# A change to a kernel

A Trainium2 kernel in raw Bass for eight cores. Each change is traced through the code before it is run; then its result is given, and at the end why.

## The reference

~~~python
import math
import jax, jax.numpy as jnp
from jax import lax
import numpy as np
D_MODEL = 1024
BATCH = 8
SEQ = 2048
DEPTH = 2
CHUNK = 64
N_MIXERS = 2
N_A = (DEPTH + 1) // 2
N_B = DEPTH // 2
GMLP_BLOCK = 128
D_GATE = 2 * D_MODEL
A_GROUPS = 8
A_GROUP_DIM = D_GATE // A_GROUPS
CONV_WIDTH = 3
D_FF = 4 * D_MODEL
LN_EPS = 1e-5
DEEPNORM_ALPHA = (2.0 * DEPTH) ** 0.25
DEEPNORM_BETA = (8.0 * DEPTH) ** -0.25
kernel_name = "hybrid_sgu_shortconv_deepnorm_trunk"
def layer_norm(x, g, b):
    xf = x.astype(jnp.float32)
    mu = jnp.mean(xf, axis=-1, keepdims=True)
    var = jnp.mean(jnp.square(xf - mu), axis=-1, keepdims=True)
    y = (xf - mu) * lax.rsqrt(var + LN_EPS) * g.astype(jnp.float32) + b.astype(jnp.float32)
    return y.astype(x.dtype)
def spatial_gating_mixer(x, w_in, b_in, v_g, v_b, w_s, b_s, w_out, b_out):
    bsz, seq, _ = x.shape
    h = jax.nn.gelu(x @ w_in + b_in, approximate=False)
    u, v = h[..., :D_GATE], h[..., D_GATE:]
    v = layer_norm(v, v_g, v_b)
    v = v.reshape(bsz, seq // GMLP_BLOCK, GMLP_BLOCK, A_GROUPS, A_GROUP_DIM)
    chunk_id = jnp.arange(GMLP_BLOCK) // CHUNK
    mask = chunk_id[:, None] >= chunk_id[None, :]
    w = jnp.where(mask[None], w_s, jnp.zeros_like(w_s))
    v = jnp.einsum('gts,bnsgc->bntgc', w, v) + b_s.T[None, None, :, :, None]
    y = u * v.reshape(bsz, seq, D_GATE)
    return y @ w_out + b_out
def short_conv_mixer(x, w_in, conv_w, w_out):
    bch = x @ w_in
    b_gate = bch[..., :D_MODEL]
    c_gate = bch[..., D_MODEL:2 * D_MODEL]
    h = bch[..., 2 * D_MODEL:]
    h = c_gate * h
    h = lax.conv_general_dilated(
        h, conv_w[:, None, :].astype(h.dtype),
        window_strides=(1,), padding=[(CONV_WIDTH - 1, 0)],
        dimension_numbers=('NWC', 'WIO', 'NWC'),
        feature_group_count=D_MODEL)
    return (b_gate * h) @ w_out
def squared_relu_mlp(x, w1, w2):
    return jnp.square(jax.nn.relu(x @ w1)) @ w2
def setup_inputs(seed: int = 0) -> dict:
    key = jax.random.key(seed)
    ks = jax.random.split(key, 20)
    f32 = jnp.float32
    nrm = lambda k, shape, scale: jax.random.normal(k, shape, f32) * scale
    x = jax.random.normal(ks[0], (BATCH, SEQ, D_MODEL), f32)
    ln_g = 1.0 + nrm(ks[1], (DEPTH, 2, D_MODEL), 0.02)
    ln_b = nrm(ks[2], (DEPTH, 2, D_MODEL), 0.02)
    a_w_in = nrm(ks[3], (N_A, D_MODEL, 2 * D_GATE), D_MODEL ** -0.5)
    a_b_in = nrm(ks[4], (N_A, 2 * D_GATE), 0.02)
    a_v_g = 1.0 + nrm(ks[5], (N_A, D_GATE), 0.02)
    a_v_b = nrm(ks[6], (N_A, D_GATE), 0.02)
    a_w_s = nrm(ks[7], (N_A, A_GROUPS, GMLP_BLOCK, GMLP_BLOCK), GMLP_BLOCK ** -0.5)
    a_b_s = 1.0 + nrm(ks[8], (N_A, A_GROUPS, GMLP_BLOCK), 0.02)
    a_w_out = nrm(ks[9], (N_A, D_GATE, D_MODEL), DEEPNORM_BETA * D_GATE ** -0.5)
    a_b_out = nrm(ks[10], (N_A, D_MODEL), 0.02)
    b_w_in = nrm(ks[11], (N_B, D_MODEL, 3 * D_MODEL), D_MODEL ** -0.5)
    b_conv = nrm(ks[12], (N_B, CONV_WIDTH, D_MODEL), CONV_WIDTH ** -0.5)
    b_w_out = nrm(ks[13], (N_B, D_MODEL, D_MODEL), DEEPNORM_BETA * D_MODEL ** -0.5)
    mlp_w1 = nrm(ks[14], (DEPTH, D_MODEL, D_FF), D_MODEL ** -0.5)
    mlp_w2 = nrm(ks[15], (DEPTH, D_FF, D_MODEL), DEEPNORM_BETA * D_FF ** -0.5)
    return {"x": x, "ln_g": ln_g, "ln_b": ln_b,
            "a_w_in": a_w_in, "a_b_in": a_b_in, "a_v_g": a_v_g, "a_v_b": a_v_b,
            "a_w_s": a_w_s, "a_b_s": a_b_s, "a_w_out": a_w_out, "a_b_out": a_b_out,
            "b_w_in": b_w_in, "b_conv": b_conv, "b_w_out": b_w_out,
            "mlp_w1": mlp_w1, "mlp_w2": mlp_w2}
def reference(x, ln_g, ln_b, a_w_in, a_b_in, a_v_g, a_v_b, a_w_s, a_b_s, a_w_out,
              a_b_out, b_w_in, b_conv, b_w_out, mlp_w1, mlp_w2):
    alpha = jnp.asarray(DEEPNORM_ALPHA, x.dtype)
    for i in range(DEPTH):
        j = i // N_MIXERS
        if i % N_MIXERS == 0:
            mix = spatial_gating_mixer(x, a_w_in[j], a_b_in[j], a_v_g[j], a_v_b[j],
                                       a_w_s[j], a_b_s[j], a_w_out[j], a_b_out[j])
        else:
            mix = short_conv_mixer(x, b_w_in[j], b_conv[j], b_w_out[j])
        x = layer_norm(alpha * x + mix, ln_g[i, 0], ln_b[i, 0])
        x = layer_norm(alpha * x + squared_relu_mlp(x, mlp_w1[i], mlp_w2[i]),
                       ln_g[i, 1], ln_b[i, 1])
    return x
~~~

## The kernel

This version passes the check below. Parts that the changes do not touch are left out, as marked.

~~~python
from contextlib import ExitStack
import numpy as np
import concourse.bass as bass
import concourse.mybir as mybir
from concourse.bass_utils import run_bass_kernel_spmd
F32 = mybir.dt.float32
BF16 = mybir.dt.bfloat16
AF = mybir.ActivationFunctionType
ALU = mybir.AluOpType
D = 1024
SEQ = 2048
NB = 8
TH = 1024
NT = TH // 128
ALPHA = float((2.0 * 2) ** 0.25)
EPS = 1e-5
ENGINES = ("pe", "act", "dve", "pool", "sp")
GEMM = 0.2165
# ... lines 19 to 34 left out
        self.fn, cost, _ = alts[eng]
        self.held = False
        self.is_dma = is_dma
        self.stream = stream
        self.cost = cost
        self.xfer = xfer
        self.table = table
# ... lines 42 to 47 left out
class Prog:
# ... lines 49 to 54 left out
        self.bank_busy = {}
    def add(self, eng, fn, reads=(), writes=(), is_dma=False, stream=None, cost=0.2, xfer=0.0, table=None, lock=None):
        if lock is None:
            lock = eng == "pool" and not is_dma
        return self.record({eng: (fn, cost, lock)}, reads, writes, is_dma, stream, xfer, table)
    def either(self, alts, reads=(), writes=()):
# ... lines 61 to 89 left out
        for s_, _ in op.deps:
# ... lines 91 to 99 left out
    def schedule(self):
# ... lines 101 to 129 left out
        table = None
        left = len(self.ops)
        self.order = []
        while left:
# ... lines 134 to 178 left out
            if e == "act" and op.table is not None and op.table != table:
                c += 1.3
                table = op.table
# ... lines 182 to 233 left out
    def finalize(self):
        self.schedule()
        known = {e: {} for e in ENGINES}
        for op in self.order:
# ... lines 238 to 249 left out
            for k, (v, src) in sorted(need.items(), key=lambda kv: -kv[1][1].fin):
# ... lines 251 to 256 left out
                if k[0] == "dma":
                    op.waits.append(("dma", src.stream, v))
                else:
                    src.signal = True
                    op.waits.append(("eng", src, None))
# ... lines 262 to 269 left out
    def emit_engine(self, name, eng, sem_eng, sem_dma):
        for op in self.eng_ops[name]:
# ... lines 272 to 276 left out
            ins = op.fn(eng)
            if op.is_dma:
                ins.then_inc(sem_dma[op.stream], 16)
            elif op.signal:
                ins.then_inc(sem_eng[name], 1)
# ... lines 282 to 288 left out
def prepare_weights(inp):
# ... lines 290 to 296 left out
    wsm = np.concatenate([_fblocks(a_w_in[:, :2048]), _fblocks(b_w_in[:, :1024]), _fblocks(w1[0]), _fblocks(w1[1])], axis=0)
# ... lines 298 to 301 left out
    for cb in range(2):
        big.append(_tblock(a_w_out, 0, 2048, cb * 512))
    for l in range(2):
        for fh in range(2):
            for cb in range(2):
                big.append(_tblock(w2[l], fh * 2048, 2048, cb * 512))
    big.append(np.concatenate([_tblock(b_w_out, 0, 1024, 0), _tblock(b_w_out, 0, 1024, 512)], axis=1))
    for i in (1, 2):
        big.append(np.concatenate([_tblock(b_w_in, 0, 1024, i * 1024), _tblock(b_w_in, 0, 1024, i * 1024 + 512)], axis=1))
    wbig = np.ascontiguousarray(np.stack(big, axis=0))
# ... lines 312 to 320 left out
    rows = np.zeros((12, 1024), np.float32)
    ln_g = f(inp["ln_g"]); ln_b = f(inp["ln_b"])
    for l in range(2):
        for s in range(2):
            rows[l * 2 + s] = ln_g[l, s]
            rows[4 + l * 2 + s] = ln_b[l, s]
    rows[8] = f(inp["a_b_out"])[0]
    rows[9:11] = b_in[2048:].reshape(2, 1024)
    rows[11] = f(inp["a_b_s"])[0].reshape(1024)
    wsT = np.ascontiguousarray(f(inp["a_w_s"])[0].transpose(2, 0, 1).reshape(128, 1024))
    return {"wsm": wsm, "wbig": wbig, "cols": cols, "rows": rows, "wsT": wsT}
# ... lines 332 to 338 stand in the diff
M_DMA = (0, 1, 2, 3, 4, 5, 6, 7)
KEEP_O = 3
# ... lines 341 to 347 stand in the diff
def B_(i):
    return [("B", i, 0), ("B", i, 1)]
def X_(tt):
    return [("xres", tt, 0), ("xres", tt, 1)]
def build_nc(layers=(0, 1)):
    nc = bass.Bass("TRN2", target_bir_lowering=False)
    x_d = nc.dram_tensor("x", [SEQ, D], F32, kind="ExternalInput")
    wsm_d = nc.dram_tensor("wsm", [88, 128, 1024], F32, kind="ExternalInput")
    wbig_d = nc.dram_tensor("wbig", [15, 128, 8192], F32, kind="ExternalInput")
    cols_d = nc.dram_tensor("cols", [128, NCOLS], F32, kind="ExternalInput")
    rows_d = nc.dram_tensor("rows", [12, 1024], F32, kind="ExternalInput")
    wsT_d = nc.dram_tensor("wsT", [128, 1024], F32, kind="ExternalInput")
    out_d = nc.dram_tensor("out", [SEQ, D], F32, kind="ExternalOutput")
    x_ap = x_d.ap()
    out_ap = out_d.ap()
    wsm_ap = wsm_d.ap()
    wbig_ap = wbig_d.ap()
    def row_bc(r0, n, parts=128):
        return bass.AP(rows_d, r0, [[0, parts], [1, n]])
    es = ExitStack()
    with es:
        def sb(name, shape, dt):
            return es.enter_context(nc.sbuf_tensor(name, shape, dt))
        xres = sb("xres", [128, NT, D], F32)
        xT = sb("xT", [128, 8, TH], BF16)
        H = sb("H", [128, 16, TH], BF16)
        wbig = [sb(f"wbig{i}", [128, 16, 512], BF16) for i in range(4)]
        wsm = [sb(f"wsm{i}", [128, 8, 128], BF16) for i in range(NSM)]
        scrA = sb("scrA", [128, 2052], F32)
        scrB = [sb(f"scrB{i}", [128, 1024], F32) for i in range(2)]
        t1 = [sb(f"t1_{i}", [128, 512], F32) for i in range(2)]
        xball = sb("xball", [128, 3 * D], BF16)
        xb = ([xball[:, i * D:(i + 1) * D] for i in range(3)]
              + [scrB[i].bitcast(BF16)[:, j * D:(j + 1) * D] for i in range(2) for j in range(2)])
        xb_keys = [("xb", i) for i in range(3)] + [("B", i, j) for i in range(2) for j in range(2)]
        lnc = sb("lnc", [128, 2, D], F32)
# ... lines 384 to 387 left out
        ident = sb("ident", [128, 128], BF16)
        cols = sb("cols_sb", [128, NCOLS], F32)
        convst = sb("convst", [128, 8, 2], F32)
        st = [sb(f"st{i}", [128, 4, 6], F32) for i in range(2)]
        mv = [sb(f"mv{i}", [128, 2], F32) for i in range(2)]
        rs = [sb(f"rs{i}", [128, 1], F32) for i in range(2)]
        nm = [sb(f"nm{i}", [128, 1], F32) for i in range(2)]
        mhalf = sb("mhalf", [128, 1], F32)
        sel = sb("sel", [128, 1], F32)
        psum = [es.enter_context(nc.psum_tensor(f"ps{i}", [128, 512], F32)) for i in range(8)]
        vn = ([xres[:, i, :].bitcast(BF16) for i in range(4)] + [s_.bitcast(BF16)[:] for s_ in scrB]
              + [xres[:, 4 + i, :].bitcast(BF16) for i in range(2)])
        vn_keys = [X_(i) for i in range(4)] + [B_(0), B_(1), X_(4), X_(5)]
        vraw = [scrA[:, 0:2048], xres[:, 6:8, :].rearrange("p a b -> p (a b)")]
        vraw_keys = [[A_(q * 512, (q + 1) * 512) for q in range(4)], [[("xres", 6 + q // 2, q % 2)] for q in range(4)]]
# ... lines 403 to 409 stand in the diff
            assert not P.bank_busy.get(b, False)
            return b
        def use_sm(blk):
            slot = state["sm"] % NSM
            state["sm"] += 1
            P.add("pool", lambda e: e.dma_start(out=wsm[slot][:].rearrange("p a b -> p (a b)"), in_=wsm_ap[blk]),
                  writes=[("ws", slot)], is_dma=True, stream=("ws", slot), cost=0.55, xfer=0.52)
            return slot
        def use_big(blk):
            slot = state["big"] % 4
            state["big"] += 1
            for q in range(4):
                P.add("pool", lambda e, q=q: e.dma_start(
                    out=wbig[slot][:, 4 * q:4 * q + 4, :].rearrange("p a b -> p (a b)"),
                    in_=wbig_ap[blk][:, q * 2048:(q + 1) * 2048]),
                    writes=[("wb", slot, q)], is_dma=True, stream=("wb", slot, q), cost=0.55, xfer=1.05)
            return slot
        def load_x(h, tt, queue="sp"):
            r0 = (h * NT + tt) * 128
            P.add(queue, lambda e: e.dma_start(out=xres[:, tt, :], in_=x_ap[r0:r0 + 128, :]),
                  writes=X_(tt), is_dma=True, stream=("xr", tt, queue), cost=0.7, xfer=0.52)
        xb_plan = []
        def next_xb():
            if xb_plan:
                return xb_plan.pop(0)
            xs = state["xb"] % 3
            state["xb"] += 1
            return xs
        def cast_x(h, tt):
            xs = next_xb()
            assert all(x_ != xs for x_, _ in pend_T)
            if h == 1:
                r0 = (NT + tt) * 128
                P.add("pool", lambda e: e.dma_start(out=xb[xs], in_=x_ap[r0:r0 + 128, :]),
                      writes=[xb_keys[xs]], is_dma=True, stream=("xbl", xs), cost=0.55, xfer=0.52)
            else:
                P.add("dve", lambda e: e.tensor_copy(xb[xs], xres[:, tt, :]),
                      reads=X_(tt), writes=[xb_keys[xs]], cost=0.82)
            if h == 1 and tt in X_DMA:
                dma_T(xs, tt)
            else:
                pend_T.append((xs, tt))
        def dma_T(xs, tt):
            P.add("sp", lambda e: e.dma_start_transpose(out=xT[:, :, tt * 128:(tt + 1) * 128], in_=xb[xs]),
                  reads=[xb_keys[xs]], writes=[("xT", tt, 0), ("xT", tt, 1)], is_dma=True, stream=("xt", xs),
                  cost=0.7, xfer=0.8)
        def load_row(dst, key, r0, stream):
            P.add("sp", lambda e: e.dma_start(out=dst, in_=row_bc(r0, 1024)), writes=key, is_dma=True,
                  stream=stream, cost=0.4, xfer=0.8)
# ... lines 459 to 480 stand in the diff
            s = state["stat"] % 2
            state["stat"] += 1
            for i in range(2):
                P.add("dve", lambda e, i=i: e.bn_stats(st[s][:, i, :], z[:, i * 512:(i + 1) * 512]), reads=[zk[i]],
                      writes=[("st", s, i)], cost=0.65)
            P.add("dve", lambda e: e.bn_aggr(mv[s][:], st[s][:, 0:2, :]), reads=[("st", s, 0), ("st", s, 1)],
                  writes=[("mv", s)], cost=0.21)
            P.add("act", lambda e: e.activation(out=rs[s][:], in_=mv[s][:, 1:2], func=AF.Sqrt, bias=EPS),
                  reads=[("mv", s)], writes=[("rs", s)], cost=0.2, table="sqrt")
            P.add("dve", lambda e: e.reciprocal(rs[s][:], rs[s][:]), reads=[("rs", s)], writes=[("rs", s)], cost=0.17)
            out, ok = z, zk
            if mode == "final":
                o = state["ost"] % 2
                state["ost"] += 1
                out, ok = scrB[o][:], B_(o)
            P.add("dve", lambda e: e.scalar_tensor_tensor(out=z, in0=z, scalar=mv[s][:, 0:1], in1=lnc[:, 0, :],
                                                           op0=ALU.subtract, op1=ALU.mult),
                  reads=zk + [("mv", s), "lnc_g"], writes=zk, cost=1.22)
            P.add("dve", lambda e: e.scalar_tensor_tensor(out=out, in0=z, scalar=rs[s][:], in1=lnc[:, 1, :],
                                                           op0=ALU.mult, op1=ALU.add),
                  reads=zk + [("rs", s), "lnc_b"], writes=ok, cost=1.22)
            if mode == "final":
                r0 = (h * NT + tt) * 128
                P.add("sp", lambda e: e.dma_start(out=out_ap[r0:r0 + 128, :], in_=out), reads=ok, is_dma=True,
                      stream=("out", o), cost=0.4, xfer=0.52)
            else:
                xs = next_xb()
                assert all(x_ != xs for x_, _ in pend_T)
                P.either([("act", lambda e: e.activation(out=xb[xs], in_=z, func=AF.Copy), 1.06, False),
                          ("dve", lambda e: e.tensor_copy(xb[xs], z), 0.7, True)],
                         reads=zk, writes=[xb_keys[xs]])
                if on_pe:
# ... lines 513 to 518 stand in the diff
                _, bs, dc = slot
                e0, c0 = (dc // 4) * 8, (dc % 4) * 128
                w = [wbig[bs][:, e0 + kc, c0:c0 + 128] for kc in range(8)]
                wk = [("wb", bs, e0 // 4), ("wb", bs, e0 // 4 + 1)]
            else:
                w = [wsm[slot][:, kc, :] for kc in range(8)]
                wk = [("ws", slot)]
            def mm(e):
                ins = None
                for kc in range(8):
                    ins = e.matmul(psum[bk][:], w[kc], xT[:, kc, tb * 512:(tb + 1) * 512],
                                   start=(kc == 0), stop=(kc == 7))
                return ins
            P.add("pe", mm, reads=wk + [("xT", tb * 4 + i, q) for i in range(4) for q in range(2)],
                  writes=[("ps", bk)], cost=8 * GEMM)
            return bk
        todo = []
        def bias_banks():
            bks = [next_bank() for _ in range(4)]
            def mm(e):
                ins = None
                for q in range(4):
                    ins = e.matmul(psum[bks[q]][:], ones_bf[32 * q:32 * q + 32, :], bhl[32 * q:32 * q + 32, :],
                                   start=True, stop=False)
                return ins
            P.add("pe", mm, reads=["bhl", "ones"], writes=[("ps", b) for b in bks], cost=0.35)
            return bks
        def gemm_T(tt, slot, ent0, nk, src, src_keys, opened=None, between=None):
            bk = next_bank() if opened is None else opened
            for g in range(0, nk, 8):
                def mm(e, g=g):
                    ins = None
                    for kc in range(g, min(g + 8, nk)):
                        ins = e.matmul(psum[bk][:], src[:, kc, tt * 128:(tt + 1) * 128],
                                       wbig[slot][:, ent0 + kc, :],
                                       start=(kc == 0 and opened is None), stop=(kc == nk - 1))
                    return ins
                rd = [("wb", slot, q) for q in range((ent0 + g) // 4, (ent0 + g + 7) // 4 + 1)]
                rd += src_keys(g, min(g + 8, nk))
                P.add("pe", mm, reads=rd, writes=[("ps", bk)], cost=8 * GEMM)
                if between is not None:
                    for _ in range(between[g // 8]):
                        if todo:
                            fn, args = todo.pop(0)
                            fn(*args)
            return bk
        def h_keys(tt):
            return lambda a, b: [("H", kc, tt) for kc in range(a, b)]
        def x_keys(tt):
            return lambda a, b: [("xT", tt, 0), ("xT", tt, 1)]
        def f_groups(n, g0):
            out = [list(range(g0))]
            while out[-1][-1] < n - 1:
# ... lines 572 to 590 stand in the diff
              cost=0.4, xfer=0.04)
        for tt in range(4, NT):
            load_x(0, tt, "pool")
        P.add("dve", lambda e: e.memset(t1[0][:, 0:128], 1.0), writes=[("t1", 0)])
        P.add("pool", lambda e: e.affine_select(out=t1[0][:, 0:128], in_=t1[0][:, 0:128], pattern=[[-1, 128]],
                                                compare_op=ALU.is_equal, fill=0.0, base=0, channel_multiplier=1),
              reads=[("t1", 0)], writes=[("t1", 0)], cost=0.3)
        P.add("dve", lambda e: e.tensor_copy(ident[:], t1[0][:, 0:128]), reads=[("t1", 0)], writes=["ident"])
        P.add("dve", lambda e: e.tensor_copy(sel[:], t1[0][:, 0:1]), reads=[("t1", 0)], writes=["sel"], cost=0.1)
        for q in range(1, 4):
            P.add("dve", lambda e, q=q: e.tensor_tensor(sel[:], sel[:], t1[0][:, 32 * q:32 * q + 1], op=ALU.add),
# ... lines 602 to 604 left out
        def init_layer0():
            P.add("pool", lambda e: e.dma_start(out=wsT[:].rearrange("p a b -> p (a b)"), in_=wsT_d.ap()),
                  writes=["wsT"], is_dma=True, stream="c1", cost=0.7, xfer=0.52)
            P.add("dve", lambda e: e.memset(wsT[64:128, :, 0:64], 0.0), reads=["wsT"], writes=["wsT"], cost=0.5)
            load_row(lnc[:, 1, :], ["lnc_b"], 11 * 1024, "lncb")
# ... lines 610 to 612 left out
            for q in range(4):
                P.add("sp", lambda e, q=q: e.dma_start(out=scrA[32 * q:32 * q + 2, 0:512],
# ... lines 615 to 620 left out
            P.add("dve", lambda e: e.tensor_tensor(row, row, hi, op=ALU.subtract),
                  reads=B_(1) + bq, writes=ak, cost=0.7)
            P.add("dve", lambda e: e.tensor_tensor(hi, hi, row, op=ALU.subtract), reads=ak, writes=B_(1), cost=0.7)
            P.add("dve", lambda e: e.scalar_tensor_tensor(out=bhl[:], in0=hi, scalar=sel[:], in1=row,
                                                          op0=ALU.mult, op1=ALU.add),
                  reads=B_(1) + ak + ["sel"], writes=["bhl"], cost=0.75)
        def init_bias2(g0):
            bk = next_bank()
            def mm(e):
                ins = None
                for i in range(4):
                    ins = e.matmul(psum[bk][:, i * 128:(i + 1) * 128], ones_bf[:], wsT[:, g0 + i, :],
                                   start=True, stop=True)
                return ins
            P.add("pe", mm, reads=["ones", "wsT"], writes=[("ps", bk)], cost=0.24)
            for i in range(4):
                g = g0 + i
                for c in (2 * g, 2 * g + 1):
                    P.add("dve", lambda e, g=g, i=i, c=c: e.scalar_tensor_tensor(
                        out=bias2[:, c, :], in0=psum[bk][:, i * 128:(i + 1) * 128], scalar=cols[:, 32 + c:33 + c],
                        in1=lnc[:, 1, g * 128:(g + 1) * 128], op0=ALU.mult, op1=ALU.add),
                        reads=[("ps", bk), "cols", "lnc_b"], writes=[("bias2", c)], cost=0.35)
# ... lines 643 to 654 stand in the diff
                            out=H[:, fc, tb * 512:(tb + 1) * 512], in_=psum[bk][:], func=AF.Gelu,
# ... lines 656 to 662 stand in the diff
                    os_ = (use_big(BIG_BASE["a_out"]), use_big(BIG_BASE["a_out"] + 1))
                    def v_cb(tt, cb, bank):
                        r, rk = vraw[tt % 2], vraw_keys[tt % 2]
                        bk = gemm_T(tt, vs[cb // 2], (cb % 2) * 8, 8, xT, x_keys(tt), opened=bank)
                        P.add("act", lambda e: e.activation(
                            out=r[:, cb * 512:(cb + 1) * 512], in_=psum[bk][:], func=AF.Gelu),
                            reads=[("ps", bk)], writes=rk[cb], cost=0.6, table="gelu")
                    def v_stat(tt):
                        r, rk = vraw[tt % 2], vraw_keys[tt % 2]
                        s = state["stat"] % 2
                        state["stat"] += 1
                        for q in range(4):
                            P.add("dve", lambda e, q=q: e.bn_stats(st[s][:, q, :], r[:, q * 512:(q + 1) * 512]),
                                  reads=rk[q], writes=[("st", s, q)], cost=0.62)
                        P.add("dve", lambda e: e.bn_aggr(mv[s][:], st[s][:]), reads=[("st", s, q) for q in range(4)],
                              writes=[("mv", s)], cost=0.27)
                        P.add("dve", lambda e: e.tensor_scalar(rs[s][:], mv[s][:, 1:2], EPS, None, op0=ALU.add),
                              reads=[("mv", s)], writes=[("rs", s)], cost=0.17)
                        P.add("pool", lambda e: e.tensor_tensor(rs[s][:], rs[s][:], mhalf[:], op=ALU.pow),
                              reads=[("rs", s), "mhalf"], writes=[("rs", s)], cost=0.7)
                        P.add("act", lambda e: e.activation(out=nm[s][:], in_=mv[s][:, 0:1], func=AF.Copy, scale=-1.0),
                              reads=[("mv", s)], writes=[("nm", s)], cost=0.2)
                        P.add("act", lambda e: e.activation(out=nm[s][:], in_=nm[s][:], func=AF.Identity,
                                                            scale=rs[s][:]),
                              reads=[("nm", s), ("rs", s)], writes=[("nm", s)], cost=0.2)
                        return s
                    def v_norm(tt, s):
                        r, rk = vraw[tt % 2], vraw_keys[tt % 2]
                        P.either([("dve", lambda e: e.tensor_scalar(vn[tt], r, mv[s][:, 0:1], rs[s][:],
                                                                    op0=ALU.subtract, op1=ALU.mult), 1.35, True),
                                  ("act", lambda e: e.activation(out=vn[tt], in_=r, func=AF.Identity, scale=rs[s][:],
                                                                 bias=nm[s][:]), 2.1, False)],
                                 reads=sum(rk, []) + [("mv", s), ("rs", s), ("nm", s)], writes=vn_keys[tt])
                    def sgu(t0, n, c):
                        bk = next_bank()
                        w = n * 128
                        def mm(e):
                            ins = None
                            for i in range(n):
                                ins = e.matmul(psum[bk][:, i * 128:(i + 1) * 128],
                                               vn[t0 + i][:, c * 128:(c + 1) * 128],
                                               wsT[:, c // 2, :], start=True, stop=True)
                            return ins
# ... lines 706 to 741 left out
                    for tt in range(NT):
                        bks = bias_banks()
# ... lines 744 to 780 left out
                else:
# ... lines 782 to 784 left out
                    def f_dc(dc, tb):
# ... lines 786 to 808 left out
                        P.add("act", lambda e: e.activation(
                            out=scrB[1][:, cs * 512:(cs + 1) * 512], in_=scrA[:, lo:lo + 512], func=AF.Identity,
                            scale=cols[:, 48 + 16 + dc:48 + 17 + dc]),
                            reads=A_(lo, lo + 512) + ["cols"], writes=[("B", 1, cs)], cost=0.72)
                        for k in (1, 0):
                            P.add("dve", lambda e, k=k: e.scalar_tensor_tensor(
                                out=scrB[1][:, cs * 512:(cs + 1) * 512],
                                in0=scrA[:, lo - 2 + k:lo - 2 + k + 512],
                                scalar=cols[:, 48 + k * 8 + dc:48 + k * 8 + dc + 1],
                                in1=scrB[1][:, cs * 512:(cs + 1) * 512],
                                op0=ALU.mult, op1=ALU.add),
                                reads=A_(lo - 2 + k, lo - 2 + k + 512) + ["cols", ("B", 1, cs)],
                                writes=[("B", 1, cs)], cost=0.75)
                        P.add("dve", lambda e: e.tensor_tensor(
                            H[:, dc, tb * 512:(tb + 1) * 512], psum[bb_][:],
                            scrB[1][:, cs * 512:(cs + 1) * 512], op=ALU.mult),
                            reads=[("ps", bb_), ("B", 1, cs)],
                            writes=[("H", dc, tb * 4 + i) for i in range(4)], cost=0.69)
                    def t_b(tt, mode):
                        for cb in range(2):
                            bk = gemm_T(tt, bo, cb * 8, 8, H, h_keys(tt))
                            P.add("dve", lambda e, tt=tt, cb=cb, bk=bk: e.scalar_tensor_tensor(
                                out=xres[:, tt, cb * 512:(cb + 1) * 512], in0=xres[:, tt, cb * 512:(cb + 1) * 512],
                                scalar=ALPHA, in1=psum[bk][:], op0=ALU.mult, op1=ALU.add),
                                reads=[("ps", bk), ("xres", tt, cb)], writes=[("xres", tt, cb)], cost=0.69)
                        emit_ln(h, tt, mode, tt not in B_DMA)
                        flush_T(keep=2)
                    for tb in range(2):
                        for dc in range(8):
                            f_dc(dc, tb)
                            if tb == 0:
                                if pend_T:
# ... lines 841 to 849 stand in the diff
                        state["t1"] += 1
                        tk = [("t1", ts), ("t1h", ts)]
                        P.add("act", lambda e: e.activation(out=t1[ts][:], in_=psum[bk][:], func=AF.Relu),
                              reads=[("ps", bk)], writes=tk, cost=0.6)
                        hk = [("H", fc, tb * 4 + i) for i in range(4)]
                        hs = H[:, fc, tb * 512:(tb + 1) * 512]
# ... lines 856 to 865 stand in the diff
                                P.add("dve", lambda e, tt=tt, sl=sl, bk=bk: e.scalar_tensor_tensor(
                                    out=xres[:, tt, sl], in0=xres[:, tt, sl],
                                    scalar=ALPHA, in1=psum[bk][:], op0=ALU.mult, op1=ALU.add),
                                    reads=[("ps", bk), ("xres", tt, cb)], writes=[("xres", tt, cb)], cost=0.69)
                            else:
                                P.add("dve", lambda e, tt=tt, sl=sl, bk=bk: e.tensor_tensor(
# ... lines 872 to 878 stand in the diff
        flush_T()
        P.finalize()
        streams = list(P.dma_streams.keys())
        sem_eng = {e: es.enter_context(nc.semaphore(f"s_{e}")) for e in ENGINES}
        sem_dma = {s_: es.enter_context(nc.semaphore("d_" + "_".join(str(t) for t in (s_ if isinstance(s_, tuple) else (s_,)))))
                   for s_ in streams}
        block = es.enter_context(nc.Block())
        @block.tensor
        def _(e):
            P.emit_engine("pe", e, sem_eng, sem_dma)
        @block.scalar
        def _(e):
            P.emit_engine("act", e, sem_eng, sem_dma)
        @block.vector
        def _(e):
            P.emit_engine("dve", e, sem_eng, sem_dma)
        @block.gpsimd
        def _(e):
            P.emit_engine("pool", e, sem_eng, sem_dma)
        @block.sync
        def _(e):
            P.emit_engine("sp", e, sem_eng, sem_dma)
# ... lines 901 to 928 left out
~~~

## The check

Each version is built for the chip and then run in the instruction-level simulator with its race detector on. The run must end, and the outputs must be finite and agree with the reference within bounds. A version can fail by a data race, a semaphore race, a deadlock, NaN or inf, wrong values, a read of memory that it has not written, or a refusal by the build. The simulator fills memory that was never written with NaN and refuses most reads of bytes that still belong to an earlier tile. The race detector takes semaphore waits and drains, with what follows from them, as order. Queue order serves between TensorE's matmuls and transposes, except in the row-tile case below; on another engine it does not order a compute instruction's write after an earlier compute instruction's read, whatever the distance. It also counts as data races, when nothing orders them, two engines on one PSUM bank and 32-partition quadrant, reads included; two matmuls from different row tiles of one tiling mode into one bank and quadrant; and two Pool instructions in which different Q7 cores both read or both write the same 16 partitions, the cores being counted from each operand's start partition. A wait on an engine's compute instruction covers its earlier compute instructions. Most reads of SBUF or PSUM bytes last written under another tensor's name are refused, padding included.

## Change 1, to the kernel above

~~~diff
--- before.py
+++ after.py
@@ -332,7 +332,7 @@
 SM_BASE = {"a_u": 0, "b_in": 16, "w1_0": 24, "w1_1": 56}
 BIG_BASE = {"a_v": 0, "a_out": 2, "w2_0": 4, "w2_1": 8, "b_out": 12, "b_in_c": 13, "b_in_h": 14}
 NCOLS = 73
-NSM = 7
+NSM = 8
 O_DMA = (0, 1, 2, 3, 4, 5)
 X_DMA = (0, 1, 2, 3, 4, 5, 6, 7)
 B_DMA = (0, 1, 2)
@@ -341,7 +341,8 @@
 GROUPS = ((0, 2), (2, 2), (4, 2), (6, 2))
 V_SPREAD = ((0, 0, 0, 0), (0, 0, 0, 0), (0, 0, 0, 2), (2, 2, 2, 2), (2, 2, 2, 2), (2, 2, 2, 2), (2, 2, 2, 2), (2, 2, 2, 2))
 SPREAD = ((2, 2), (2, 2), (1, 2), (1, 2), (1, 2), (1, 2), (2, 1), (0, 0))
-G0 = 7
+G0 = 8
+G_START = 7
 A_ATOMS = [0, 2, 512, 514, 1024, 1026, 1028, 1536, 1540, 2048, 2052]
 def A_(lo, hi):
     return [("A", a) for a, b in zip(A_ATOMS, A_ATOMS[1:]) if a < hi and b > lo]
@@ -403,7 +404,6 @@
         P = Prog()
         state = {"bank": 0, "sm": 0, "big": 0, "t1": 0, "xb": 0, "stat": 0, "ost": 0, "t1s": 0, "csb": 0}
         pend_T = []
-        todo_x = []
         def next_bank():
             b = state["bank"] % 8
             state["bank"] += 1
@@ -459,22 +459,23 @@
         def load_ln_consts(idx):
             load_row(lnc[:, 0, :], ["lnc_g"], idx * 1024, "lncg")
             load_row(lnc[:, 1, :], ["lnc_b"], (4 + idx) * 1024, "lncb")
+        def do_T(xs, tt, bks):
+            def tr(e):
+                ins = None
+                for c in range(8):
+                    ins = e.matmul(psum[bks[c // 4]][:, (c % 4) * 128:(c % 4 + 1) * 128],
+                                   xb[xs][:, c * 128:(c + 1) * 128], ident[:], start=True, stop=True)
+                return ins
+            P.add("pe", tr, reads=[xb_keys[xs], "ident"], writes=[("ps", bks[0]), ("ps", bks[1])], cost=0.5)
+            for q in range(2):
+                P.add("act", lambda e, q=q: e.activation(
+                    out=xT[:, 4 * q:4 * q + 4, tt * 128:(tt + 1) * 128],
+                    in_=psum[bks[q]][:].rearrange("p (c t) -> p c t", c=4), func=AF.Copy),
+                    reads=[("ps", bks[q])], writes=[("xT", tt, q)], cost=0.6)
         def flush_T(keep=0, upto=NT):
             while len(pend_T) > keep and pend_T[0][1] <= upto:
                 xs, tt = pend_T.pop(0)
-                bks = (next_bank(), next_bank())
-                def tr(e, xs=xs, bks=bks):
-                    ins = None
-                    for c in range(8):
-                        ins = e.matmul(psum[bks[c // 4]][:, (c % 4) * 128:(c % 4 + 1) * 128],
-                                       xb[xs][:, c * 128:(c + 1) * 128], ident[:], start=True, stop=True)
-                    return ins
-                P.add("pe", tr, reads=[xb_keys[xs], "ident"], writes=[("ps", bks[0]), ("ps", bks[1])], cost=0.5)
-                for q in range(2):
-                    P.add("act", lambda e, q=q, tt=tt, bks=bks: e.activation(
-                        out=xT[:, 4 * q:4 * q + 4, tt * 128:(tt + 1) * 128],
-                        in_=psum[bks[q]][:].rearrange("p (c t) -> p c t", c=4), func=AF.Copy),
-                        reads=[("ps", bks[q])], writes=[("xT", tt, q)], cost=0.6)
+                do_T(xs, tt, (next_bank(), next_bank()))
         def emit_ln(h, tt, mode, on_pe):
             z = xres[:, tt, :]
             zk = X_(tt)
@@ -513,6 +514,48 @@
                     pend_T.append((xs, tt))
                 else:
                     dma_T(xs, tt)
+        def end_columns(tt, slot):
+            for c0 in (0, 256):
+                bk = next_bank()
+                def mm(e, c0=c0, bk=bk):
+                    ins = None
+                    for kc in range(16):
+                        ins = e.matmul(psum[bk][:, 0:256], H[:, kc, tt * 128:(tt + 1) * 128],
+                                       wbig[slot][:, kc, c0:c0 + 256], start=(kc == 0), stop=(kc == 15))
+                    return ins
+                P.add("pe", mm, reads=[("wb", slot, q) for q in range(4)] + [("H", kc, tt) for kc in range(16)],
+                      writes=[("ps", bk)], cost=8 * GEMM)
+                z = xres[:, tt, 512 + c0:768 + c0]
+                P.add("dve", lambda e, z=z, bk=bk: e.tensor_tensor(z, z, psum[bk][:, 0:256], op=ALU.add),
+                      reads=[("ps", bk)], writes=[("xe", c0)], cost=0.4)
+        def end_ln(tt):
+            z = xres[:, tt, :]
+            s = state["stat"] % 2
+            state["stat"] += 1
+            keys = [("xres", tt, 0), ("xres", tt, 0), ("xe", 0), ("xe", 256)]
+            for i in range(4):
+                P.add("dve", lambda e, i=i: e.bn_stats(st[s][:, i, :], z[:, i * 256:(i + 1) * 256]), reads=[keys[i]],
+                      writes=[("st", s, i)], cost=0.35)
+            P.add("dve", lambda e: e.bn_aggr(mv[s][:], st[s][:]), reads=[("st", s, q) for q in range(4)],
+                  writes=[("mv", s)], cost=0.27)
+            P.add("act", lambda e: e.activation(out=rs[s][:], in_=mv[s][:, 1:2], func=AF.Sqrt, bias=EPS),
+                  reads=[("mv", s)], writes=[("rs", s)], cost=0.2, table="sqrt")
+            P.add("dve", lambda e: e.reciprocal(rs[s][:], rs[s][:]), reads=[("rs", s)], writes=[("rs", s)], cost=0.17)
+            o = state["ost"] % 2
+            r0 = (NT + tt) * 128
+            zk = [[("xres", tt, 0)], [("xe", 0), ("xe", 256)]]
+            for q in range(2):
+                P.add("dve", lambda e, q=q: e.scalar_tensor_tensor(
+                    out=z[:, q * 512:(q + 1) * 512], in0=z[:, q * 512:(q + 1) * 512], scalar=mv[s][:, 0:1],
+                    in1=lnc[:, 0, q * 512:(q + 1) * 512], op0=ALU.subtract, op1=ALU.mult),
+                    reads=[("mv", s), "lnc_g"], writes=zk[q], cost=0.69)
+            for q in range(2):
+                cl = slice(q * 512, (q + 1) * 512)
+                P.add("dve", lambda e, cl=cl: e.scalar_tensor_tensor(
+                    out=scrB[o][:, cl], in0=z[:, cl], scalar=rs[s][:], in1=lnc[:, 1, cl], op0=ALU.mult, op1=ALU.add),
+                    reads=zk[q] + [("rs", s), "lnc_b"], writes=[("B", o, q)], cost=0.69)
+                P.add("sp", lambda e, cl=cl: e.dma_start(out=out_ap[r0:r0 + 128, cl], in_=scrB[o][:, cl]),
+                      reads=[("B", o, q)], is_dma=True, stream=("out", 2 + q), cost=0.4, xfer=0.26)
         def gemm_F(slot, tb):
             bk = next_bank()
             if isinstance(slot, tuple):
@@ -572,19 +615,85 @@
                 a = out[-1][-1] + 1
                 out.append(list(range(a, min(a + 2, n))))
             return out
-        def f_phase(blocks, evac):
+        def f_phase(blocks, evac, meanwhile=()):
             for gi, grp in enumerate(f_groups(len(blocks), G0)):
                 slots = {i: use_sm(blocks[i]) for i in grp}
                 for tb in range(2):
+                    opened = {}
+                    if gi == 0 and tb == 1:
+                        for i in grp[:2]:
+                            opened[i] = next_bank()
+                            part_F(slots[i], opened[i], 512, 896)
+                        flush_T()
                     for k, i in enumerate(grp):
-                        bk = gemm_F(slots[i], tb)
+                        if i in opened:
+                            bk = opened[i]
+                            part_F(slots[i], bk, 896, 1024)
+                        else:
+                            bk = gemm_F(slots[i], tb)
                         evac(i, tb, bk, gi == 0 and tb == 0)
-                        if gi == 0 and tb == 0 and k in (1, 2, 3, 4):
-                            flush_T(keep=max(0, len(pend_T) - 1))
-                            if todo_x:
-                                cast_x(0, todo_x.pop(0))
+                        if gi == 0 and tb == 0:
+                            if k < len(meanwhile):
+                                meanwhile[k]()
+                            elif k - len(meanwhile) < 4 and k > 0:
+                                flush_T(keep=max(0, len(pend_T) - 1))
                     if gi == 0 and tb == 0:
-                        flush_T()
+                        flush_T(keep=1)
+        def part_F(slot, bk, c0, c1):
+            b0 = c0 // 512 * 512
+            def mm(e):
+                ins = None
+                for kc in range(8):
+                    ins = e.matmul(psum[bk][:, c0 - b0:c1 - b0], wsm[slot][:, kc, :], xT[:, kc, c0:c1],
+                                   start=(kc == 0), stop=(kc == 7))
+                return ins
+            P.add("pe", mm, reads=[("ws", slot)] + [("xT", i, q) for i in range(c0 // 128, c1 // 128) for q in range(2)],
+                  writes=[("ps", bk)], cost=8 * (c1 - c0) / 512 * GEMM + 0.02)
+        def f_start(blocks, evac):
+            groups = f_groups(len(blocks), G_START)
+            slots = {i: use_sm(blocks[i]) for i in groups[0]}
+            def transpose(bks=None):
+                xs, tt = pend_T.pop(0)
+                do_T(xs, tt, bks or (next_bank(), next_bank()))
+            for tt in range(3):
+                cast_x(0, tt)
+                transpose()
+            early = [next_bank(), next_bank(), next_bank()]
+            cast_x(0, 3)
+            for c0, c1 in ((0, 256), (256, 384)):
+                for i in range(2):
+                    part_F(slots[i], early[i], c0, c1)
+            transpose()
+            part_F(slots[2], early[2], 0, 384)
+            for i in groups[0]:
+                if i < 3:
+                    part_F(slots[i], early[i], 384, 512)
+                    evac(i, 0, early[i], True)
+                else:
+                    if i == 4:
+                        cast_x(0, 4)
+                        cast_x(0, 5)
+                        tb = (next_bank(), next_bank())
+                        transpose(tb)
+                    evac(i, 0, gemm_F(slots[i], 0), True)
+            cast_x(0, 6)
+            transpose(tb)
+            cast_x(0, 7)
+            fb = [next_bank() for _ in groups[0]]
+            for tt in range(4, NT):
+                for k, i in enumerate(groups[0]):
+                    part_F(slots[i], fb[k], tt * 128, tt * 128 + 128)
+                    if tt == NT - 1:
+                        evac(i, 1, fb[k], True)
+                    if k == 1 and pend_T and tt > 4:
+                        transpose(tb)
+                if tt == 4:
+                    transpose(tb)
+            for grp in groups[1:]:
+                sl = {i: use_sm(blocks[i]) for i in grp}
+                for t_ in range(2):
+                    for i in grp:
+                        evac(i, t_, gemm_F(sl[i], t_), False)
         for tt in range(4):
             load_x(0, tt)
         P.add("sp", lambda e: e.dma_start(out=cols[:], in_=cols_d.ap()), writes=["cols"], is_dma=True, stream="c0",
@@ -643,12 +752,7 @@
         for h in range(2):
             for li, l in enumerate(layers):
                 last_layer = (li == len(layers) - 1)
-                if li == 0 and h == 0:
-                    for tt in range(7):
-                        cast_x(0, tt)
-                        if tt < 4:
-                            flush_T()
-                    todo_x.append(7)
+                meanwhile = ()
                 if l == 0:
                     def evac_u(fc, tb, bk, early):
                         P.add("act", lambda e: e.activation(
@@ -656,7 +760,7 @@
                             bias=cols[:, fc:fc + 1]),
                             reads=[("ps", bk), "cols"], writes=[("H", fc, tb * 4 + i) for i in range(4)], cost=0.69,
                             table="gelu")
-                    f_phase([SM_BASE["a_u"] + fc for fc in range(16)], evac_u)
+                    (f_start if h == 0 else f_phase)([SM_BASE["a_u"] + fc for fc in range(16)], evac_u)
                     if h == 0:
                         init_layer0()
                     vs = (use_big(BIG_BASE["a_v"]), use_big(BIG_BASE["a_v"] + 1))
@@ -841,9 +945,9 @@
                                     flush_T(keep=len(pend_T) - 1)
                             elif dc % 2 == 1:
                                 t_b(dc // 2, "normal")
-                    for tt in range(4, NT):
+                    for tt in range(4, 6):
                         t_b(tt, "normal")
-                load_ln_consts(l * 2 + 1)
+                    meanwhile = [lambda: t_b(6, "normal"), lambda: t_b(7, "normal")]
                 for fh in range(2):
                     def evac_h(fc, tb, bk, early):
                         ts = state["t1"] % 2
@@ -856,10 +960,17 @@
                         P.either([("act", lambda e: e.activation(out=hs, in_=t1[ts][:], func=AF.Square), 0.63, False),
                                   ("dve", lambda e: e.tensor_tensor(hs, t1[ts][:], t1[ts][:], op=ALU.mult), 0.69,
                                    False)], reads=tk, writes=hk)
-                    f_phase([SM_BASE[f"w1_{l}"] + fh * 16 + fc for fc in range(16)], evac_h)
+                    f_phase([SM_BASE[f"w1_{l}"] + fh * 16 + fc for fc in range(16)], evac_h, meanwhile)
+                    meanwhile = ()
+                    if fh == 0:
+                        load_ln_consts(l * 2 + 1)
                     s01 = (use_big(BIG_BASE[f"w2_{l}"] + fh * 2), use_big(BIG_BASE[f"w2_{l}"] + fh * 2 + 1))
                     for tt in range(NT):
+                        ending = fh == 1 and last_layer and h == 1 and tt == NT - 1
                         for cb in range(2):
+                            if ending and cb == 1:
+                                end_columns(tt, s01[1])
+                                continue
                             bk = gemm_T(tt, s01[cb], 0, 16, H, h_keys(tt))
                             sl = slice(cb * 512, (cb + 1) * 512)
                             if fh == 0:
@@ -872,7 +983,10 @@
                                     xres[:, tt, sl], xres[:, tt, sl], psum[bk][:], op=ALU.add),
                                     reads=[("ps", bk), ("xres", tt, cb)], writes=[("xres", tt, cb)], cost=0.69)
                         if fh == 1:
-                            emit_ln(h, tt, "final" if last_layer else "normal", tt not in M_DMA)
+                            if ending:
+                                end_ln(tt)
+                            else:
+                                emit_ln(h, tt, "final" if last_layer else "normal", tt not in M_DMA)
                             if last_layer and h == 0:
                                 cast_x(1, tt)
                             flush_T(upto=tt - 2)
~~~

### Trace

1. The hunks, in order.
   - `NSM` 7→8: one more `wsm` tile, 2,048 B per partition.
   - `G0` 7→8, new `G_START = 7`: group sizes.
   - `todo_x` removed.
   - `do_T` is split from `flush_T` and takes a bank pair.
   - New `end_columns`, `end_ln`: `xres[:, 7, :]`, keys `("xe", c0)`, streams `("out", 2)` and `("out", 3)`.
   - `f_phase` gains `meanwhile` and split second-half matmuls; new `part_F`, `f_start`.
   - The opening `cast_x` loop goes; `f_start` runs at h=0, layer 0.
   - `t_b(6)`, `t_b(7)` move into `meanwhile`; `load_ln_consts(l*2+1)` moves after the first MLP `f_phase`.
   - The last tile uses `end_columns` and `end_ln`.

2. Space. The printed large tensors are xres 32,768, xT 16,384, H 32,768, wbig 65,536, wsm 16,384, scrA 8,208, scrB 8,192, t1 4,096, xball 6,144 and lnc 8,192, or 198,672 B. Small printed ones add under 1 KiB. The declarations of `wsT`, `bias2`, `ones_bf` and `bhl` are left out. The Trainium skill's SBUF page gives about 208 KiB usable, 212,992 B, so roughly 13 KiB remains for them. Even an fp32 `bias2` of 8,192 B, with 2,048 + 256 + 1,024 for the rest, leaves over 1 KiB. No overflow can be shown.

3. `f_start`, xb slots. Casts 0 to 3 take slots 0, 1, 2, 0, each popped by a transpose before its slot returns. Casts 4 and 5 take 1 and 2; tile 4 is popped. Cast 6 takes 0 while tile 5 holds 2; tile 5 is popped; cast 7 takes 1 while tile 6 holds 0. The assertion in `cast_x` never trips.

4. `f_start`, banks up to the group loop, from `state["bank"] = 0`. Transposes of tiles 0, 1, 2 take (0,1), (2,3), (4,5). `early` is 6, 7, 0. The transpose of tile 3 takes 1 and 2. `part_F` writes columns 0:256, 256:384 and 384:512 of banks 6 and 7, and 0:384 and 384:512 of bank 0. Each piece is a closed group (`start=(kc == 0)`), so a later piece clearing the bank's bits leaves finished data alone, as the Trainium skill's PSUM page says. None of 1 and 2 meets 6, 7 or 0, so this stretch is sound.

5. Group loop: i = 0, 1, 2 evacuate 6, 7, 0. i = 3 takes bank 3. At i = 4, `tb = (next_bank(), next_bank())` is (4, 5), tile 4 is transposed there, and the matmul takes 6. i = 5 takes 7 and i = 6 takes 0.

6. Second half: `fb = [next_bank() for _ in groups[0]]`. `f_groups(16, 7)` starts with `list(range(7))`, so `fb` is 1, 2, 3, 4, 5, 6, 7. Is `tb` outside `fb`? Seven and two make nine, and there are eight banks; `fb[3]` is 4 and `fb[4]` is 5, exactly `tb`. A different starting counter only shifts both sets together. The bank assertion in `next_bank` does not evidently help: tile 5's transpose was already followed by its ACT reads when `fb` was taken, and later `transpose(tb)` calls never go through `next_bank`. How `bank_busy` is set is left out.

7. Follow the data. `pend_T` holds tiles 6 and 7.
   - tt = 4: `part_F(slots[i], fb[k], 512, 640)` writes columns 0:128 of banks 1 to 7. No evacuation occurs, since `evac` runs only at `tt == NT - 1`. Then `if tt == 4: transpose(tb)` sends tile 6 into all 512 columns of banks 4 and 5 with `start=True`. The pending columns 0:128 of fc = 3 and fc = 4 are overwritten.
   - tt = 5: k = 0, 1 write banks 1 and 2; the transpose of tile 7 rewrites banks 4 and 5; k = 3, 4 then write columns 128:256.
   - tt = 6: columns 256:384. tt = 7: columns 384:512, then `evac(i, 1, fb[k], True)` reads all 512 columns.
   Nothing writes columns 0:128 of banks 4 and 5 again. They hold transposed x of tile 7, chunks 0 and 4, when Gelu reads them.

8. Could this be a race first? Every one of these operations names `("ps", 4)` or `("ps", 5)`: the transpose writes both, the ACT copies read them, and `part_F` and `evac` name them too. The recorded order part, transpose, copy, part, evacuate is therefore kept by dependencies, and transpose and part are both TensorE instructions. The overwrite is ordered and finite. No wait cycle arises, since each dependency points to an operation placed earlier in `self.order`.

9. Size of the error. `H[:, 3, 512:640]` and `H[:, 4, 512:640]` become gelu(x of tile 7 + bias) in place of gelu(x·w + bias). That is 256 of 2,048 gate channels for 128 tokens of h = 0. Both quantities have unit scale, so the wrong values are unrelated to the right ones. Some 12 percent of the products entering `w_out` are replaced for every output column of those tokens, and the residual and two layers carry it to the output.

10. Later `f_phase`: group 0 has eight slots, matching `NSM`. With tb = 1, two banks are opened with columns 0:384, reading xT tiles 4, 5, 6; `flush_T(keep=1)` has issued tile 6 and leaves tile 7, whose transpose takes two further banks. `part_F(…, 896, 1024)` fills 384:512 after it. The opened banks are distinct from the flush's, so the mistake of step 6 does not recur. `t_b(6)` and `t_b(7)` still use the old `lnc`, and the reload is recorded after both.

11. `end_columns` updates `xres[:, 7, 512:1024]` without naming `("xres", 7, 1)`. Is the earlier DVE write from fh = 0 ordered before it? That write reads a PSUM bank; the next matmul in that bank waits for it, and the fh = 1 matmuls reuse every bank before filling H for tiles 4 to 7. The new matmul reads all that H and DVE waits on it, so the chain closes. In `end_ln`, `bn_stats` reads both `xe` keys, `bn_aggr` follows, and the subtraction waits through `("mv", s)`. `ost` is 15, so o = 1; the `("B", 1, q)` keys order the writes after tile 5's store, and each half has its own stream.

12. Forecast: the build and ordering checks printed show nothing to stop on, while step 7 corrupts gate values on every schedule that respects the keys. The likeliest first failure is finite, wrong output. The remaining doubt is a left-out builder check on an unread bank, and how loose the bounds are for 128 affected tokens.

Verdict before the run: it gives wrong values (chance of passing: 5 in 100).

### Result

The version gave wrong values.

~~~text
output 0 (8, 2048, 1024): relative error 3.829e-02 (under 2e-2 is asked for); farthest at (6, 580, 692): -1.2085628509521484 for -0.25569164752960205
~~~

## Trying a fix

Step 7: row 580 of batch 6, where the message puts the farthest value, lies in token tile 4 (512 to 639), whose pending columns in banks 4 and 5 are overwritten. Seven `fb` banks and two `tb` banks need nine of eight; six and a fresh pair fit.

~~~diff
--- before.py
+++ after.py
@@ -343,5 +343,5 @@
 SPREAD = ((2, 2), (2, 2), (1, 2), (1, 2), (1, 2), (1, 2), (2, 1), (0, 0))
 G0 = 8
-G_START = 7
+G_START = 6
 A_ATOMS = [0, 2, 512, 514, 1024, 1026, 1028, 1536, 1540, 2048, 2052]
 def A_(lo, hi):
@@ -681,4 +681,5 @@
             cast_x(0, 7)
             fb = [next_bank() for _ in groups[0]]
+            tb = (next_bank(), next_bank())
             for tt in range(4, NT):
                 for k, i in enumerate(groups[0]):
~~~

After i = 5 takes bank 7, `fb` becomes 0 to 5 and the new `tb` 6 and 7, so tiles 6 and 7 are transposed outside every pending bank. Tile 5 still uses 4 and 5 before `fb` is written. Slots remain within `NSM`, and SBUF does not grow. The rotated bank numbers reach later phases, and a second numerical fault may have been hidden; both look unlikely, since printed uses take banks by key and evacuate them. Chance of passing: 90 in 100.

The patched version passed the check.

The run confirms that the output agrees within bounds and that no race or deadlock is reported; the patched version was not run on a chip. The patch cures the fault. It gives up one block of the opening group, six in place of seven, so one sum fewer is held open beside the transposes. The two edits were tested only together. `f_phase` needs no such repair, since its transposes take fresh banks from the rotation and no fixed pair, and its two opened banks are evacuated before the rotation comes back to them.

## Why change 1 failed

The deciding rule comes from the code: columns that hold a result not yet evacuated must not be written by a transpose, and `do_T` writes all 512 columns of both its banks. The Trainium skill's PSUM page adds that a first matmul overwrites the elements it writes. Before the change, `gemm_F` filled a whole bank and the evacuation followed at once, with the transposes taking their banks by rotation. A chip would give wrong values too (not run), because the overwrite is ordered.

The trace in hindsight. The forecast was right for the right cause. Steps 6 and 7 decided it. Recounted, the printed space, the xb slots, the banks and the `ost` value agree with the code. Step 10 is wrong on one point: `flush_T(keep=1)` does not leave tile 7, because the calls `flush_T(keep=max(0, len(pend_T) - 1))` inside the group loop pop one tile at each k from 1 to 3, or from 2 to 5 after the two entries of `meanwhile`, and have already issued tiles 6 and 7. Its conclusion holds all the more, since no transpose is then pending while the two banks are open. Step 2 rested on guessed shapes for left-out tensors, and step 6 left open how `bank_busy` is set. The result settles that the build accepted the space, that no check stopped the run on the lost bank, and that the bounds catch wrong gate values for 128 tokens per core. The patched version passed with `end_columns` and `end_ln` as the change wrote them, which agrees with step 11 on order; for step 8, the failing run reported wrong values and no race.

To carry over. When a change holds several PSUM results open in pieces while other work writes fixed banks, add the open banks to the fixed ones against eight and list the actual indices that the rotating counter hands out. Dependency keys order an overwrite of an unfinished result; they do not prevent it.
